# A change to a kernel

A Trainium2 kernel in raw Bass. Each change is traced through the code before it is run; then its result is given, and at the end why.

## The inputs

From the reference program:

~~~python
D_MODEL = 2048
BATCH = 1
SEQ = 256
DEPTH = 1
CHUNK = 64
Q_BLOCK = 128
MIX_WIDTH = D_MODEL
ATTN_WIDTH = MIX_WIDTH // 2
RET_WIDTH = MIX_WIDTH - ATTN_WIDTH
ATTN_HEADS = 8
HEAD_DIM = ATTN_WIDTH // ATTN_HEADS
KV_HEADS = 2
KV_WIDTH = KV_HEADS * HEAD_DIM
IDX_HEADS = 16
IDX_DIM = 64
TOPK_MAX = 256
RET_HEADS = 8
RET_DK = RET_WIDTH // RET_HEADS
RET_DV = RET_WIDTH // RET_HEADS
ROT_BASE = 10000.0
N_GROUPS = 4
EXPERTS_PER_GROUP = 8
N_EXPERTS = N_GROUPS * EXPERTS_PER_GROUP
TOP_EXPERTS = 2
EXPERT_FF = D_MODEL // 4
EPS = 1e-6
IN_SPLITS = (ATTN_WIDTH, KV_WIDTH, KV_WIDTH,
             IDX_HEADS * IDX_DIM, IDX_DIM, IDX_HEADS,
             RET_WIDTH, RET_WIDTH, RET_WIDTH, RET_WIDTH)
IN_WIDTH = sum(IN_SPLITS)
kernel_name = "hybrid_dsa_retention_hmoe"
_drawn_inputs = setup_inputs
def setup_inputs(seed: int = 0) -> dict:
    key = jax.random.key(seed)
    ks = jax.random.split(key, 16)
    f32 = jnp.float32
    def nrm(k, shape, fan_in):
        return jax.random.normal(k, shape, f32) * (fan_in ** -0.5)
    def gain(k, shape):
        return 1.0 + 0.01 * jax.random.normal(k, shape, f32)
    return {
        "x": jax.random.normal(ks[0], (BATCH, SEQ, D_MODEL), f32),
        "norm1_g": gain(ks[1], (DEPTH, D_MODEL)),
        "w_in": nrm(ks[2], (DEPTH, D_MODEL, IN_WIDTH), D_MODEL),
        "q_norm_g": gain(ks[3], (DEPTH, HEAD_DIM)),
        "k_norm_g": gain(ks[4], (DEPTH, HEAD_DIM)),
        "idx_k_ln_w": gain(ks[5], (DEPTH, IDX_DIM)),
        "idx_k_ln_b": 0.01 * jax.random.normal(ks[6], (DEPTH, IDX_DIM), f32),
        "ret_norm_g": gain(ks[7], (DEPTH, RET_WIDTH)),
        "w_out": nrm(ks[8], (DEPTH, MIX_WIDTH, D_MODEL), MIX_WIDTH),
        "norm2_g": gain(ks[9], (DEPTH, D_MODEL)),
        "w_group": nrm(ks[10], (DEPTH, D_MODEL, N_GROUPS), D_MODEL),
        "w_router": nrm(ks[11], (DEPTH, N_GROUPS, D_MODEL, EXPERTS_PER_GROUP), D_MODEL),
        "w1": nrm(ks[12], (DEPTH, N_EXPERTS, D_MODEL, EXPERT_FF), D_MODEL),
        "w3": nrm(ks[13], (DEPTH, N_EXPERTS, D_MODEL, EXPERT_FF), D_MODEL),
        "w2": nrm(ks[14], (DEPTH, N_EXPERTS, EXPERT_FF, D_MODEL), EXPERT_FF),
    }
def setup_inputs(seed=0):
    import zlib
    import numpy as np
    out = dict(_drawn_inputs(seed))
    spreads = {}
    factors = {'q_norm_g': 5.297,
     'k_norm_g': 6.074,
     'idx_k_ln_b': 4.309,
     'ret_norm_g': 4.447,
     'norm2_g': 3.047}
    for name, (base, spread) in spreads.items():
        noise = np.random.default_rng([zlib.crc32(name.encode()), seed]).standard_normal(out[name].shape)
        drawn = base * np.exp(spread * noise) if base else spread * noise
        out[name] = __import__('jax').numpy.asarray(drawn.astype(out[name].dtype))
    for name, factor in factors.items():
        out[name] = (out[name] * factor).astype(out[name].dtype)
    return out
~~~

## The kernel

This version passes the check below. Parts that the changes do not touch are left out, as marked.

~~~python
import math
from contextlib import ExitStack
import numpy as np
import concourse.bass as bass
from concourse import mybir
F32 = mybir.dt.float32
F32R = mybir.dt.float32r
I32 = mybir.dt.int32
U32 = mybir.dt.uint32
ALU = mybir.AluOpType
ACT = mybir.ActivationFunctionType
AX = mybir.AxisListType.X
P = 128
SEQ, D = 256, 2048
TH = SEQ // P
C = D // P
CHUNK = 64
HEADS, HD, KV = 8, 128, 2
IH, ID = 16, 64
TOPK = min(256, SEQ // 4)
GROUPS, PER_GROUP = 4, 8
EXPERTS, FF = 32, 512
J = FF // P
EPS = 1e-6
IN_WIDTH = 1024 + 256 + 256 + 1024 + 64 + 16 + 4 * 1024
AQ, AK, AV, IQ, IK, IW, RQ, RK, RV, RG = 0, 1024, 1280, 1536, 2560, 2624, 2640, 3664, 4688, 5712
NB = 512
BLOCKS = 14
BW = 2 * -(-IN_WIDTH // (2 * BLOCKS))
SLOTS = 64
PAIRS = EXPERTS // 2
PASSES = SEQ // SLOTS
SENT, HIDDEN, OFF = -3.0e38, -1.0e38, -1.0e30
ORDER = [3, 4, 5, 0, 1, 2] + list(range(6, BLOCKS))
BLOCK_UNITS = 8
UNITS = BLOCK_UNITS * BLOCKS
RAW = 4
SPLIT = 4
RING = 12
OUT_CHUNK = 0
MOE_CHUNK = C
PAIR_CHUNKS = 24
IDENT, BEFORE, ONES, COS, SIN, REL, IOTA = 0, 128, 256, 384, 512, 640, 896
CONSTS = IOTA + SEQ
SSQ, RSTD, QKS, QKR, MU, VAR, M8, NEG, SUM, RCP, RETS, RETR, EPS_AT, SSQ2, RSTD2 = (
    0, 2, 4, 24, 44, 48, 52, 68, 84, 100, 116, 132, 148, 150, 154)
LOG_GAMMA = [math.log1p(-2.0 ** (-5 - h)) for h in range(HEADS)]
def chunk_slot(k):
    return (k + 8) % RING
def chunk_landed(k):
    return 16 * (k // RING + 1)
def build(nc, x, norm1_g, w_in, q_norm_g, k_norm_g, idx_k_ln_w, idx_k_ln_b, ret_norm_g, w_out,
          norm2_g, w_group, w_router, w1, w3, w2, consts, out):
    ctx = ExitStack()
    with ctx:
        def sb(name, shape, dt=F32):
            return ctx.enter_context(nc.sbuf_tensor(name, shape, dt))
        def sem(name):
            return ctx.enter_context(nc.semaphore(name))
        base = (nc.sbuf_base + 31) // 32 * 32
        ring = sb("ring", [P, RING, 2048])
        zT_hi, zT_lo, w_hi, w_lo = (
            nc.alloc_sbuf_tensor_at(name, [P, 4096], F32R, offset=base + i * 4 * 4096)
            for i, name in enumerate(("zT_hi", "zT_lo", "w_hi", "w_lo")))
        xs = sb("xs", [P, TH, D])
        flat = sb("flat", [P, TH * IN_WIDTH])
        buf_a = sb("buf_a", [P, 4096])
        buf_b = sb("buf_b", [P, 4096])
        const = sb("const", [P, CONSTS])
        st = sb("st", [P, 160])
        flag = sb("flag", [P, 1], I32)
        idx8 = sb("idx8", [P, TH, 2, 8], U32)
        p_t = sb("p_t", [P, 2, 512])
        ps = ctx.enter_context(nc.psum_tensor("ps", [P, 8, 512], F32))
        proj = flat[:, :].rearrange("p (t n) -> p t n", t=TH)
        ident = const[:, IDENT:IDENT + P]
        before = const[:, BEFORE:BEFORE + P]
        ones = const[:, ONES:ONES + P]
        iota = const[:, IOTA:IOTA + SEQ]
        z = buf_a[:, :].rearrange("p (t n) -> p t n", t=TH)
        zT = buf_b[:, :].rearrange("p (c t) -> p c t", c=C)
        g_row = flat[:, 0:D]
        g2_row = flat[:, RV:RV + D]
        rot = buf_a[:, 0:2048].rearrange("p (a h d) -> p a h d", a=4, h=HEADS)
        sq = buf_a[:, 0:2 * 1280].rearrange("p (t n) -> p t n", t=TH)
        gain_q = buf_a[:, 3328:3456]
        gain_k = buf_a[:, 3456:3584]
        ln_w = buf_a[:, 3584:3648]
        ln_b = buf_a[:, 3648:3712]
        ik_dup = buf_a[:, 3712:3968].rearrange("p (t n) -> p t n", t=TH)
        prob = buf_a[:, 2048:4096].rearrange("p (b h s) -> p b h s", b=4, h=2)
# ... lines 92 to 104 left out
        def mixedT(c, n=1):
            base = (IN_WIDTH if c % 8 >= 4 else 0) + (IQ if c >= HEADS else 0) + (c % 4) * SEQ
            return flat[:, base:base + n * SEQ]
        rb = IN_WIDTH + RV
# ... lines 109 to 123 left out
        posm = flat[:, rb + 1616:rb + 1680].rearrange("p (t e) -> p t e", t=TH)
        h_e = flat[:, 0:2048].rearrange("p (c s) -> p c s", c=C)
        y_sb = flat[:, 2048:4096]
        pick_p = flat[:, 6800:7056].rearrange("p (t e s) -> p t e s", t=TH, e=2)
        gate_p = flat[:, 7056:7312].rearrange("p (t e s) -> p t e s", t=TH, e=2)
        gate_T = flat[:, 7312:7568]
        e_sb = flat[:, 7568:8080]
        hm = flat[:, 8080:8592]
        hm_T = flat[:, 8592:9104].rearrange("p (j s) -> p j s", j=J)
        x_v = x.rearrange("b (t p) d -> (b t) p d", p=P)
        out_v = out.rearrange("b (t p) d -> (b t) p d", p=P)
        w_in_v = w_in.rearrange("l (p c) n -> (l p) c n", c=C)
        w_out_v = w_out.rearrange("l (c p) n -> p (l c) n", p=P)
        w1_v = w1.rearrange("l e (p c) f -> (l e) p (c f)", c=C)
        w3_v = w3.rearrange("l e (p c) f -> (l e) p (c f)", c=C)
        w2_v = w2.rearrange("l e (p j) n -> (l e) p (j n)", j=J)
        landed = [sem(f"landed{i}") for i in range(RING)]
        x_in = [sem("x_in0"), sem("x_in1")]
        const_in, g1_in, gains_in = sem("const_in"), sem("g1_in"), sem("gains_in")
        ret_gain_in, g2_in, router_in = sem("ret_gain_in"), sem("g2_in"), sem("router_in")
        stored = sem("stored")
        ring_used = sem("ring_used")
        raw_landed = [sem(f"raw_landed{i}") for i in range(RAW)]
        hi_done, lo_done = sem("hi_done"), sem("lo_done")
        unit_used = sem("unit_used")
        z_done, z_turned = sem("z_done"), sem("z_turned")
        zT_hi_done, zT_lo_done = sem("zT_hi_done"), sem("zT_lo_done")
        zT_by_act, zT_by_dve = sem("zT_by_act"), sem("zT_by_dve")
        ssq_done, root_done, rstd_ready = sem("ssq_done"), sem("root_done"), sem("rstd_ready")
        evacuated = sem("evacuated")
        qk_ssq, qk_root, qk_done = sem("qk_ssq"), sem("qk_root"), sem("qk_done")
        qk_squared, qk_scaled = sem("qk_squared"), sem("qk_scaled")
        ik_var, ik_root = sem("ik_var"), sem("ik_root")
        eps_set = sem("eps_set")
        index_ready, rotated, silu_exp, silu_done = sem("index_ready"), sem("rotated"), sem("silu_exp"), sem("silu_done")
        bank_full, act_freed, dve_freed = sem("bank_full"), sem("act_freed"), sem("dve_freed")
        relu_read = sem("relu_read")
        scored, exp_done, prob_ready = sem("scored"), sem("exp_done"), sem("prob_ready")
# ... lines 162 to 175 left out
        def s(*us):
            return [("s", u, "dve") for u in us]
        def a(kind, *what):
            return [(kind, w, "act") for w in what]
# ... lines 180 to 188 left out
        def freed(n):
            who = uses[n][2]
            signal = {"act": act_freed, "dve": dve_freed, "inner": inner_ready}[who]
            return signal, sum(1 for w in uses[:n + 1] if w[2] == who)
        def bank(kind, what):
            return ps[:, 4 + number[(kind, what)] % 4, :]
        def zT_part(k):
            return zT[:, k % 4 * 4:k % 4 * 4 + 4, k // 4 * P:(k // 4 + 1) * P]
        def block_cols(pos):
            col = ORDER[pos] * BW
            return col, min(BW, IN_WIDTH - col)
        def unit(u):
            pos, e = u // BLOCK_UNITS, u % BLOCK_UNITS
            return pos, (2 * e, 2 * e + 1), block_cols(pos)[1]
        def split(buf, u):
            return buf[:, (u % SPLIT) * 1024:(u % SPLIT) * 1024 + 2 * unit(u)[2]]
        def raw(u):
            n = 2 * unit(u)[2]
            return ring[:, 8 + u // 2 % RAW, (u % 2) * n:(u % 2 + 1) * n]
        def width(th):
            return (th + 1) * P
        block = ctx.enter_context(nc.Block())
        @block.sync
        def _(sp):
            sp.dma_start(xs[:, 0, :], x_v[0]).then_inc(x_in[0], 16)
            sp.dma_start(xs[:, 1, :], x_v[1]).then_inc(x_in[1], 16)
            for q in range(UNITS // 2):
                if q >= RAW:
                    sp.wait_ge(lo_done, 2 * (q - RAW) + 2)
                at = ring[:, 8 + q % RAW, :]
                cq = q % 4
                col, n = block_cols(q // 4)
                sp.dma_start(at[:, 0:4 * n].rearrange("p (c n) -> p c n", c=4),
                             w_in_v[:, 4 * cq:4 * cq + 4, col:col + n]).then_inc(raw_landed[q % RAW], 16)
            def load(k, dst, src, wait):
                if wait is not None:
                    sp.wait_ge(ring_used, wait)
                sp.dma_start(dst, src).then_inc(landed[chunk_slot(k)], 16)
            for k in range(C):
                slot = chunk_slot(k)
                if k < 4:
                    sp.wait_ge(lo_done, UNITS - 6 + 2 * k)
                elif k == 4:
                    sp.wait_ge(unit_used, UNITS)
                nh, c = k // 8, k % 8 * 2
                load(k, ring[:, slot, :].rearrange("p (c n) -> p c n", c=2),
                     w_out_v[:, c:c + 2, nh * 1024:(nh + 1) * 1024], k - RING + 1 if k >= RING else None)
            def pair(it, number):
                for n in range(PAIR_CHUNKS):
                    k = MOE_CHUNK + n
                    if n < 16:
                        q, m = n // 4, n % 4
                        src = (w1_v if m < 2 else w3_v)[bass.ds(number * 2 + m % 2, 1), :, q * 2048:(q + 1) * 2048]
                    else:
                        q, m = (n - 16) // 2, n % 2
                        src = w2_v[bass.ds(number * 2 + m, 1), :, q * 2048:(q + 1) * 2048]
                    load(k, ring[:, chunk_slot(k), :], src.rearrange("o p n -> (o p) n"),
                         it * PAIR_CHUNKS + (k - RING + 1))
            def store(base):
                for i in range(4):
                    sp.wait_ge(added, base + 2 * i + 2)
                    th, cols = i // 2, slice(i % 2 * 1024, (i % 2 + 1) * 1024)
                    sp.dma_start(out_v[th][:, cols], xs[:, th, cols]).then_inc(stored, 16)
            with sp.Fori(0, PAIRS) as it:
                pair(it, it)
            sp.wait_ge(flag_ready, 1)
            over = sp.value_load(flag[0:1, 0:1], min_val=0, max_val=1)
            with sp.If(over > 0):
                with sp.Fori(1, PASSES) as pass_:
                    with sp.Fori(0, PAIRS) as number:
                        pair(pass_ * PAIRS + number, number)
                store(8 * (PASSES * PAIRS + 1))
            with sp.Else():
                store(8 * (PAIRS + 1))
            sp.wait_ge(stored, 16 * 4)
        @block.gpsimd
        def _(pool):
            pool.dma_start(g_row, norm1_g.partition_broadcast(P).rearrange("p l n -> p (l n)")).then_inc(g1_in, 16)
            pool.dma_start(const[:, :], consts).then_inc(const_in, 16)
            pool.wait_ge(z_turned, 8)
            for dst, src in ((gain_q, q_norm_g), (gain_k, k_norm_g), (ln_w, idx_k_ln_w), (ln_b, idx_k_ln_b)):
                pool.dma_start(dst, src.partition_broadcast(P).rearrange("p l n -> p (l n)")).then_inc(gains_in, 16)
            pool.wait_ge(gains_in, 64)
            for th in range(TH):
                pool.wait_ge(qk_scaled, th + 1)
                a_q = proj[:, th, AQ:AK].rearrange("p (h d) -> p h d", d=HD)
                a_k = proj[:, th, AK:AV].rearrange("p (h d) -> p h d", d=HD)
                pool.tensor_tensor(a_q, a_q, gain_q.unsqueeze(1).broadcast_to([P, HEADS, HD]), ALU.mult)
                pool.tensor_tensor(a_k, a_k, gain_k.unsqueeze(1).broadcast_to([P, KV, HD]), ALU.mult).then_inc(qk_done, 1)
            n = 0
            pool.wait_ge(const_in, 16)
            for part, blocks in ((RQ, 8), (RK, 10)):
                pool.wait_ge(evacuated, 2 * blocks)
                for th in range(TH):
                    v = proj[:, th, part:part + 1024].rearrange("p (h a d) -> p h a d", h=HEADS, a=2)
                    cos = const[:, COS + th * 64:COS + th * 64 + 64].unsqueeze(1).broadcast_to([P, HEADS, 64])
                    sin = const[:, SIN + th * 64:SIN + th * 64 + 64].unsqueeze(1).broadcast_to([P, HEADS, 64])
                    pool.tensor_tensor(rot[:, 0], v[:, :, 0, :], cos, ALU.mult)
                    pool.tensor_tensor(rot[:, 1], v[:, :, 1, :], sin, ALU.mult)
                    pool.tensor_tensor(rot[:, 2], v[:, :, 0, :], sin, ALU.mult)
                    pool.tensor_tensor(rot[:, 3], v[:, :, 1, :], cos, ALU.mult).then_inc(pool_order, 1)
                    n += 1
                    pool.wait_ge(pool_order, n)
                    pool.tensor_tensor(v[:, :, 0, :], rot[:, 0], rot[:, 1], ALU.subtract)
                    pool.tensor_tensor(v[:, :, 1, :], rot[:, 2], rot[:, 3], ALU.add).then_inc(rotated, 1)
                    pool.wait_ge(rotated, n)
            pool.wait_ge(bank_full, number[("o", 7)] + 1)
            pool.dma_start(gain_r, ret_norm_g.partition_broadcast(P).rearrange("p l n -> p (l n)")).then_inc(ret_gain_in, 16)
            pool.wait_ge(ret_ready, 1)
            pool.dma_start(g2_row, norm2_g.partition_broadcast(P).rearrange("p l n -> p (l n)")).then_inc(g2_in, 16)
            pool.dma_start(stage_g, w_group.rearrange("l (p c) g -> (l p) c g", c=C)).then_inc(router_in, 16)
            for g in range(GROUPS):
                pool.dma_start(stage_r[:, g], w_router[0, g].rearrange("(p c) e -> p c e", c=C)).then_inc(router_in, 16)
            pool.wait_ge(logits_done, 1)
            pool.memset(y_sb, 0.0).then_inc(y_ready, 4)
            pool.memset(gate_T, 0.0).then_inc(gate_T_ready, 1)
        @block.scalar
        def _(act):
            def norm_root(dst, src, n, signal):
                nc.scalar.activation(dst, src, ACT.Sqrt, bias=st[:, EPS_AT:EPS_AT + 1], scale=1.0 / n).then_inc(signal, 1)
            act.wait_ge(eps_set, 1)
            for th in range(TH):
                act.wait_ge(x_in[th], 16)
                nc.scalar.activation(buf_b[:, th * D:(th + 1) * D], xs[:, th, :], ACT.Square,
                                     accum_out=st[:, SSQ + th:SSQ + th + 1]).then_inc(ssq_done, 1)
            act.wait_ge(ssq_done, TH)
            norm_root(st[:, RSTD:RSTD + TH], st[:, SSQ:SSQ + TH], D, root_done)
            for k in range(8):
                act.wait_ge(z_turned, k + 1)
                nc.scalar.copy(zT_hi[:, k * 512:(k + 1) * 512], ps[:, k, :]).then_inc(zT_hi_done, 1)
            def round_unit(u):
                act.wait_ge(raw_landed[u // 2 % RAW], 16 * (u // 2 // RAW + 1))
                if u >= SPLIT:
                    act.wait_ge(unit_used, u - SPLIT + 1)
                nc.scalar.copy(split(w_hi, u), raw(u)).then_inc(hi_done, 1)
            def evacuate(pos):
                col, n = block_cols(pos)
                act.wait_ge(unit_used, BLOCK_UNITS * (pos + 1))
                for th in range(TH):
                    nc.scalar.activation(proj[:, th, col:col + n], ps[:, 2 * (pos % 2) + th, 0:n], ACT.Copy,
                                         scale=st[:, RSTD + th:RSTD + th + 1]).then_inc(evacuated, 1)
            def take(kind, what, dst, extra=None, func=None):
                act.wait_ge(bank_full, number[(kind, what)] + 1)
                if extra is not None:
                    act.wait_ge(*extra)
                src = bank(kind, what)
                src = src[:, 0:dst.shape[-1]] if len(dst.shape) == 2 else src
                if func is None:
                    nc.scalar.copy(dst, src).then_inc(act_freed, 1)
                else:
                    nc.scalar.activation(dst, src, func).then_inc(act_freed, 1)
            def flat2(ap):
                return ap.rearrange("p c t -> p (c t)")
            dots = [(th, jj, par) for th, jn in ((0, 2), (1, 4)) for jj in range(jn) for par in range(2)]
            def relus(*ns):
                for n in ns:
                    take("dots", dots[n], relu[:, n % 4, :], (relu_read, n - 3) if n >= 4 else None, ACT.Relu)
            def exps(*us):
                for u in us:
                    th = units[u][0]
                    act.wait_ge(scored, u + 1)
                    for b in range(2):
                        p_u = prob[:, u % 4, b, 0:width(th)]
                        last = nc.scalar.activation(p_u, p_u, ACT.Exp, bias=st[:, NEG + 2 * u + b:NEG + 2 * u + b + 1],
                                                    accum_out=st[:, SUM + 2 * u + b:SUM + 2 * u + b + 1])
                    last.then_inc(exp_done, 1)
            def take_pt(*us):
                for u in us:
                    if u >= 2:
                        act.wait_ge(bank_full, number[("o", u - 2)] + 1)
                    take("pt", u, p_t[:, u % 2, 0:2 * width(units[u][0])])
            def take_o(*us):
                for u in us:
                    th, pr = units[u]
                    act.wait_ge(bank_full, number[("o", u)] + 1)
                    nc.scalar.copy(mixedT(2 * pr, 2).rearrange("p (h t) -> p h t", h=2)[:, :, th * P:(th + 1) * P],
                                   bank("o", u)[:, 0:2 * P].rearrange("p (h t) -> p h t", h=2)).then_inc(act_freed, 1)
            def decays(*hs):
                for hh in hs:
                    if hh >= 4:
                        act.wait_ge(inner_ready, hh - 3)
                    nc.scalar.activation(decay[:, hh % 4, :], const[:, REL:REL + 256], ACT.Exp,
                                         scale=LOG_GAMMA[hh]).then_inc(decay_ready, 1)
            act.wait_ge(rstd_ready, 1)
            for u in range(UNITS):
                round_unit(u)
                if u % BLOCK_UNITS == 3 and u >= BLOCK_UNITS + 3:
                    evacuate(u // BLOCK_UNITS - 1)
                if u == 29:
                    act.wait_ge(ik_var, 1)
                    norm_root(st[:, VAR:VAR + 2], st[:, MU + 2:MU + 4], ID, ik_root)
                if u == 32:
                    take("ik", 0, ikT)
                    for k in range(3):
                        take("iq", k, flat2(iqT[:, 2 * k:2 * k + 2, :]))
                if u == 35:
# ... lines 385 to 396 left out
                if u == 57:
                    act.wait_ge(qk_ssq, 2)
                    norm_root(st[:, QKR:QKR + 20], st[:, QKS:QKS + 20], HD, qk_root)
                if u == 62:
                    take("ak", 0, flat2(akT))
# ... lines 402 to 440 left out
            for th in range(TH):
                nc.scalar.activation(exp_g[:, th, :], proj[:, th, RG:RG + 1024], ACT.Exp, scale=-1.0).then_inc(silu_exp, 1)
            act.wait_ge(ret_ssq, 1)
            norm_root(st[:, RETR:RETR + 16], st[:, RETS:RETS + 16], HD, ret_root)
            for k in range(4):
                take("rt", k, mixedT(HEADS + 2 * k, 2))
            for i in range(4):
                nh, th = i // 2, i % 2
                act.wait_ge(x2_done, 2 * i + 2)
                nc.scalar.activation(buf_b[:, i * 1024:(i + 1) * 1024], xs[:, th, nh * 1024:(nh + 1) * 1024], ACT.Square,
                                     accum_out=st[:, SSQ2 + i:SSQ2 + i + 1]).then_inc(ssq_done, 1)
            act.wait_ge(rstd_ready, 2)
            norm_root(st[:, RSTD2:RSTD2 + TH], st[:, SSQ2:SSQ2 + TH], D, root_done)
            for k in range(0, 8, 2):
                act.wait_ge(z_turned, 8 + k + 1)
                nc.scalar.copy(zT_part(k), ps[:, k, :].rearrange("p (c t) -> p c t", c=4)).then_inc(zT_by_act, 1)
            for th in range(TH):
                act.wait_ge(g_max, th + 1)
# ... lines 459 to 464 left out
            def gathered(g):
                for j in range(4):
                    act.wait_ge(gather_done, g * 4 + (j + 1))
                    nc.scalar.copy(h_e[:, 4 * j:4 * j + 4, :].rearrange("p c s -> p (c s)"),
                                   ps[:, 2 + j % 2, :]).then_inc(h_e_ready, 1)
            act.wait_ge(ring_used, C)
            gathered(0)
            def pair(it, more=True):
                act.wait_ge(ring_used, it * PAIR_CHUNKS + (MOE_CHUNK + 16))
                nc.scalar.activation(e_sb, ps[:, 0, :], ACT.Exp, scale=-1.0).then_inc(e_done, 1)
                if more:
                    gathered(it + 1)
                act.wait_ge(hm_turned, it + 1)
                nc.scalar.copy(hm_T.rearrange("p j s -> p (j s)"), ps[:, 2, :]).then_inc(hm_T_ready, 1)
                act.wait_ge(gate_turned, it + 2)
                nc.scalar.copy(gate_T, ps[:, 3, 0:2 * P]).then_inc(gate_T_ready, 1)
                act.wait_ge(ring_used, it * PAIR_CHUNKS + (MOE_CHUNK + PAIR_CHUNKS))
                for n in range(4):
                    nc.scalar.copy(y_sb[:, n * NB:(n + 1) * NB], ps[:, 4 + n, :]).then_inc(y_ready, 1)
            with act.Fori(0, PAIRS - 1) as it:
                pair(it)
# ... lines 486 to 494 left out
        def _(v):
            order = [0]
            def ordered(ins):
                order[0] += 1
                ins.then_inc(dve_order, 1)
                v.wait_ge(dve_order, order[0])
            V = nc.vector
            V.memset(st[:, EPS_AT:EPS_AT + 1], EPS).then_inc(eps_set, 1)
            def gained(g, th, q0, q1):
                V.tensor_tensor(z[:, th, :].rearrange("p (c q) -> p c q", c=C)[:, :, q0:q1],
                                xs[:, th, 16 * q0:16 * q1].rearrange("p (q c) -> p c q", c=C),
                                g[:, 16 * q0:16 * q1].rearrange("p (q c) -> p c q", c=C), ALU.mult).then_inc(z_done, 1)
            v.wait_ge(g1_in, 16)
            for th in range(TH):
                v.wait_ge(x_in[th], 16)
                gained(g_row, th, 0, P)
            v.wait_ge(root_done, 1)
            V.reciprocal(st[:, RSTD:RSTD + TH], st[:, RSTD:RSTD + TH]).then_inc(rstd_ready, 1)
            for k in range(8):
                v.wait_ge(zT_hi_done, k + 1)
                V.tensor_tensor(zT_lo[:, k * 512:(k + 1) * 512], ps[:, k, :],
                                zT_hi[:, k * 512:(k + 1) * 512].bitcast(F32), ALU.subtract).then_inc(zT_lo_done, 1)
            def rest_unit(u):
                v.wait_ge(hi_done, u + 1)
                V.tensor_tensor(split(w_lo, u), raw(u), split(w_hi, u).bitcast(F32), ALU.subtract).then_inc(lo_done, 1)
            ik = proj[:, :, IK:IK + ID]
            iw = proj[:, :, IW:IW + IH]
            heads = HEADS + KV
            def centre_ik():
                v.wait_ge(evacuated, 6)
                ordered(V.tensor_reduce(st[:, MU:MU + 2], ik, AX, ALU.add))
                ordered(V.tensor_scalar(st[:, MU:MU + 2], st[:, MU:MU + 2], 1.0 / ID, None, ALU.mult))
                ordered(V.tensor_tensor(ik, ik, st[:, MU:MU + 2].unsqueeze(2).broadcast_to([P, TH, ID]), ALU.subtract))
                sq_i = sq[:, 0, 0:TH * ID].rearrange("p (t d) -> p t d", t=TH)
                ordered(V.tensor_tensor(sq_i, ik, ik, ALU.mult))
                V.tensor_reduce(st[:, MU + 2:MU + 4], sq_i, AX, ALU.add).then_inc(ik_var, 1)
                v.wait_ge(ik_var, 1)
                ordered(V.tensor_scalar(iw, iw, IH ** -0.5 * ID ** -0.5, None, ALU.mult))
            def finish_ik():
                v.wait_ge(ik_root, 1)
                v.wait_ge(gains_in, 64)
                ordered(V.reciprocal(st[:, VAR:VAR + 2], st[:, VAR:VAR + 2]))
                for th in range(TH):
                    ordered(V.scalar_tensor_tensor(ik[:, th], ik[:, th], st[:, VAR + th:VAR + th + 1], ln_w,
                                                   ALU.mult, ALU.mult))
                    V.tensor_tensor(ik_dup[:, th, 0:ID], ik[:, th], ln_b, ALU.add)
                    V.tensor_tensor(ik_dup[:, th, ID:2 * ID], ik[:, th], ln_b, ALU.add).then_inc(index_ready, 1)
                ordered(V.memset(score, 0.0))
            def qk_squares(th):
                v.wait_ge(qk_squared, th + 1)
                V.tensor_reduce(st[:, QKS + heads * th:QKS + heads * (th + 1)],
                                sq[:, th, :].rearrange("p (h d) -> p h d", d=HD), AX, ALU.add).then_inc(qk_ssq, 1)
            def qk_scale(th):
                if th == 0:
                    v.wait_ge(qk_root, 1)
                    ordered(V.reciprocal(st[:, QKR:QKR + 20], st[:, QKR:QKR + 20]))
                part = proj[:, th, AQ:AV].rearrange("p (h d) -> p h d", d=HD)
                r = st[:, QKR + heads * th:QKR + heads * (th + 1)]
                V.tensor_tensor(part, part, r.unsqueeze(2).broadcast_to([P, heads, HD]), ALU.mult).then_inc(qk_scaled, 1)
# ... lines 554 to 568 left out
            def hide():
                for th in range(TH):
                    w = width(th)
                    last = V.memset(score[0:CHUNK, th, w - CHUNK:w], HIDDEN)
                ordered(last)
            def choose(rounds):
                for _ in range(rounds):
                    for th in range(TH):
                        last = V.max(st[:, M8 + 8 * th:M8 + 8 * th + 8], score[:, th, 0:width(th)])
                    ordered(last)
                    for th in range(TH):
                        sc = score[:, th, 0:width(th)]
                        last = V.match_replace(sc, st[:, M8 + 8 * th:M8 + 8 * th + 8], sc, SENT)
                    ordered(last)
            def mask():
                for th in range(TH):
                    w = width(th)
                    last = V.tensor_scalar(bias[:, th, 0:w], score[:, th, 0:w], SENT, OFF, ALU.is_gt, ALU.mult)
                ordered(last)
            def scores(*us):
                for u in us:
# ... lines 590 to 599 left out
                    m = st[:, NEG + 2 * u:NEG + 2 * u + 2]
                    ordered(V.tensor_reduce(m, p_u, AX, ALU.max))
                    V.tensor_scalar(m, m, -1.0, None, ALU.mult).then_inc(scored, 1)
            def probs(*us):
                for u in us:
                    w = width(units[u][0])
                    v.wait_ge(exp_done, u + 1)
                    r = st[:, RCP + 2 * u:RCP + 2 * u + 2]
                    ordered(V.reciprocal(r, st[:, SUM + 2 * u:SUM + 2 * u + 2]))
                    p_u = prob[:, u % 4, :, 0:w]
                    V.tensor_tensor(p_u, p_u, r.unsqueeze(2).broadcast_to([P, 2, w]), ALU.mult).then_inc(prob_ready, 1)
            def inners(*hs):
                for hh in hs:
                    v.wait_ge(decay_ready, hh + 1)
                    v.wait_ge(bank_full, number[("rs", hh)] + 1)
                    b = bank("rs", hh)
                    V.scalar_tensor_tensor(inner[:, hh, 0:256], b[:, 0:256], HD ** -0.5, decay[:, hh % 4, 0:256],
                                           ALU.mult, ALU.mult)
                    V.scalar_tensor_tensor(inner[:, hh, 256:384], b[:, 256:384], HD ** -0.5,
                                           decay[:, hh % 4, 0:128], ALU.mult, ALU.mult).then_inc(inner_ready, 1)
            for u in range(UNITS):
                rest_unit(u)
                if u == 28:
                    centre_ik()
                if u == 30:
                    finish_ik()
                if u == 36:
                    index_scores(0, 1)
                if u == 39:
                    index_scores(2, 3, 4, 5)
                if u == 42:
                    index_scores(6, 7, 8, 9)
# ... lines 632 to 700 left out
            second_half(1)
            v.wait_ge(ssq_done, TH + 4)
            V.tensor_tensor(st[:, SSQ2:SSQ2 + TH], st[:, SSQ2:SSQ2 + TH], st[:, SSQ2 + TH:SSQ2 + 2 * TH],
                            ALU.add).then_inc(rstd_ready, 1)
            v.wait_ge(root_done, 2)
            ordered(V.reciprocal(st[:, RSTD2:RSTD2 + TH], st[:, RSTD2:RSTD2 + TH]))
            for k in range(1, 8, 2):
                v.wait_ge(z_turned, 8 + k + 1)
                V.tensor_copy(zT_part(k), ps[:, k, :].rearrange("p (c t) -> p c t", c=4)).then_inc(zT_by_dve, 1)
            v.wait_ge(logits_done, 1)
# ... lines 711 to 763 left out
            def slots(src, g):
                pass_, pr = (g >> 4) & (PASSES - 1), g & (PAIRS - 1)
                it = iota[:, bass.ds(pass_ * SLOTS, SLOTS)].unsqueeze(1).unsqueeze(1).broadcast_to([P, TH, 2, SLOTS])
                col = src[:, :, bass.ds(pr * 2, 2)].unsqueeze(3).broadcast_to([P, TH, 2, SLOTS])
                return it, col
            rstd2 = st[:, RSTD2:RSTD2 + TH].unsqueeze(2).unsqueeze(3).broadcast_to([P, TH, 2, SLOTS])
            def pick_tokens(g):
                it, col = slots(posm, g)
                V.tensor_tensor(pick_p, col, it, ALU.is_equal).then_inc(pick_raw, 1)
                v.wait_ge(pick_raw, g + 1)
                V.tensor_tensor(pick_p, pick_p, rstd2, ALU.mult).then_inc(pick_ready, 1)
            pick_tokens(0)
            def pair(it, more=True):
# ... lines 777 to 787 left out
                v.wait_ge(silu_step, it * 3 + 1)
                V.reciprocal(e_sb, e_sb).then_inc(silu_step, 1)
                v.wait_ge(silu_step, it * 3 + 2)
                V.tensor_tensor(e_sb, e_sb, ps[:, 0, :], ALU.mult).then_inc(silu_step, 1)
# ... lines 792 to 794 left out
            def add_scattered(it):
                for s in range(8):
                    v.wait_ge(scattered, it * 8 + (s + 1))
                    th, n = s // 4, s % 4
                    xo = xs[:, th, n * NB:(n + 1) * NB]
                    V.tensor_tensor(xo, xo, ps[:, 3 - s % 2, :], ALU.add).then_inc(added, 1)
            with v.Fori(0, PAIRS - 1) as it:
# ... lines 802 to 807 left out
                with v.Fori(PAIRS, PASSES * PAIRS - 1) as it:
                    pair(it)
                pair(PASSES * PAIRS - 1, more=False)
                add_scattered(PASSES * PAIRS)
            with v.Else():
                add_scattered(PAIRS)
        @block.tensor
        def _(pe):
            mm = nc.tensor.matmul
            def turn_z():
                for k in range(8):
                    for cc in range(2):
                        for th in range(TH):
                            c = 2 * k + cc
                            last = nc.tensor.transpose(ps[:, k, (2 * cc + th) * P:(2 * cc + th + 1) * P],
                                                       z[:, th, c * P:(c + 1) * P], ident)
                    last.then_inc(z_turned, 1)
            pe.wait_ge(const_in, 16)
            pe.wait_ge(z_done, TH)
            turn_z()
            zh = zT_hi[:, :].rearrange("p (c t) -> p c t", c=C)
            zl = zT_lo[:, :].rearrange("p (c t) -> p c t", c=C)
            def project(u):
                pos, chunks, n = unit(u)
                if pos == 0:
                    pe.wait_ge(zT_lo_done, max(TH, u + 1))
                elif u % BLOCK_UNITS == 0:
                    if pos == 1:
                        pe.wait_ge(zT_lo_done, 4)
                    else:
                        pe.wait_ge(evacuated, TH * (pos - 1))
                pe.wait_ge(lo_done, u + 1)
                for i, c in enumerate(chunks):
                    wh = split(w_hi, u)[:, i * n:(i + 1) * n]
                    wl = split(w_lo, u)[:, i * n:(i + 1) * n]
                    for th in range(TH):
                        b = ps[:, 2 * (pos % 2) + th, 0:n]
                        t = slice(th * P, (th + 1) * P)
                        mm(b, zh[:, c, t], wh, start=(c == 0), stop=False)
                        mm(b, zh[:, c, t], wl, start=False, stop=False)
                        last = mm(b, zl[:, c, t], wh, start=False, stop=(c == C - 1))
                last.then_inc(unit_used, 1)
            def fill(kind, what):
                n = number[(kind, what)]
                if n >= 4:
                    pe.wait_ge(*freed(n - 4))
                return ps[:, 4 + n % 4, :]
            def turn(kind, what, pieces):
                b = fill(kind, what)
                for i, piece in enumerate(pieces):
                    last = nc.tensor.transpose(b[:, i * P:(i + 1) * P], piece, ident)
                last.then_inc(bank_full, 1)
            def head_pair(part, k):
                return [proj[:, th, part + hh * HD:part + (hh + 1) * HD] for hh in (2 * k, 2 * k + 1) for th in range(TH)]
# ... lines 862 to 873 left out
            def scores(*us):
                for u in us:
                    th, pr = units[u]
                    pe.wait_ge(*freed(number[("aq", pr)]))
                    b = fill("s", u)
                    for k in range(2):
                        last = mm(b[:, k * 256:k * 256 + width(th)], aqT[:, 2 * pr + k, th * P:(th + 1) * P],
                                  akT[:, pr // 2, 0:width(th)], start=True, stop=True)
                    last.then_inc(bank_full, 1)
# ... lines 883 to 903 left out
            def ret_scores(*hs):
                for hh in hs:
                    b = fill("rs", hh)
                    mm(b[:, 0:256], rkT[:, hh, 0:P], rqT[:, hh, :], start=True, stop=True)
                    mm(b[:, 256:384], rkT[:, hh, P:2 * P], rqT[:, hh, P:2 * P], start=True, stop=True).then_inc(bank_full, 1)
# ... lines 909 to 977 left out
            for k in range(C):
# ... lines 979 to 986 left out
                for cc in range(2):
                    c = 2 * cp + cc
                    for th in range(TH):
                        for n in range(2):
                            last = mm(ps[:, 4 * nh + 2 * th + n, :], mixedT(c)[:, th * P:(th + 1) * P],
                                      ring[:, slot, cc * 1024 + n * NB:cc * 1024 + (n + 1) * NB],
                                      start=(c == 0), stop=(c == C - 1))
                last.then_inc(ring_used, 1)
            def turn_z2(k):
                th = k // 4
                for cc in range(4):
                    c = k % 4 * 4 + cc
                    last = nc.tensor.transpose(ps[:, k, cc * P:(cc + 1) * P], z[:, th, c * P:(c + 1) * P], ident)
                last.then_inc(z_turned, 1)
            def logits(k):
                th = k // 4
                pe.wait_ge(zT_by_act, k // 2 + 1)
                if k % 2:
                    pe.wait_ge(zT_by_dve, k // 2 + 1)
                for cc in range(4):
                    c = k % 4 * 4 + cc
                    last = mm(ps[:, 0, th * 36:th * 36 + 36], zT[:, c, th * P:(th + 1) * P], gates_w[:, c, :],
                              start=(c == 0), stop=(c == C - 1))
                return last
            pe.wait_ge(z_done, TH + 3)
            pe.wait_ge(x2_done, 8)
            for k in range(4):
                turn_z2(k)
            pe.wait_ge(z_done, TH + 4)
            for k in range(4, 8):
                turn_z2(k)
                logits(k - 4)
            for k in range(4, 8):
                last = logits(k)
            last.then_inc(logits_done, 1)
            pe.wait_ge(sel_ready, 1)
            mm(ps[:, 1, 0:32], before, sel[:, 0, :], start=True, stop=True)
            mm(ps[:, 1, 32:64], ones, sel[:, 0, :], start=True, stop=False)
# ... lines 1025 to 1027 left out
            def gather(g, waits):
                pe.wait_ge(pick_ready, g + 1)
                for j in range(4):
                    waits(j)
                    for c in range(4 * j, 4 * j + 4):
                        for th in range(TH):
                            last = mm(ps[:, 2 + j % 2, (c % 4) * P:(c % 4 + 1) * P], z[:, th, c * P:(c + 1) * P],
                                      pick_p[:, th].rearrange("p e s -> p (e s)"), start=(th == 0), stop=(th == TH - 1))
                    last.then_inc(gather_done, 1)
            def wait_copied(base):
                def waits(j):
                    if j >= 2:
                        pe.wait_ge(h_e_ready, base + (j - 1))
                return waits
            gather(0, wait_copied(0))
            def scatter(it):
                pe.wait_ge(y_ready, it * 4 + 4)
                pe.wait_ge(gate_T_ready, it + 1)
                for s in range(8):
                    if s >= 2:
                        pe.wait_ge(added, it * 8 + (8 + s - 1))
                    th, n = s // 4, s % 4
                    mm(ps[:, 3 - s % 2, :], gate_T[:, th * P:(th + 1) * P], y_sb[:, n * NB:(n + 1) * NB],
                       start=True, stop=True).then_inc(scattered, 1)
            def landed_now(it, n):
                k = MOE_CHUNK + n
                pe.wait_ge(landed[chunk_slot(k)], it * (16 * PAIR_CHUNKS // RING) + chunk_landed(k))
                return ring[:, chunk_slot(k), :]
# ... lines 1056 to 1068 left out
                def waits(j):
                    if j < 2:
                        pe.wait_ge(added, it * 8 + (16 - j))
                    else:
                        pe.wait_ge(h_e_ready, it * 4 + (4 + j - 1))
# ... lines 1074 to 1114 left out
                def waits(j):
                    if j == 0:
                        pe.wait_ge(added, PAIRS * 8 + 8)
                    elif j == 1:
                        pe.wait_ge(gate_T_ready, PAIRS + 1)
                    else:
                        pe.wait_ge(h_e_ready, PAIRS * 4 + (j - 1))
# ... lines 1122 to 1136 left out
    for th in range(TH):
# ... lines 1138 to 1144 left out
NAMES = ["x", "norm1_g", "w_in", "q_norm_g", "k_norm_g", "idx_k_ln_w", "idx_k_ln_b", "ret_norm_g", "w_out",
         "norm2_g", "w_group", "w_router", "w1", "w3", "w2"]
def kernel(**inputs):
# ... lines 1148 to 1152 left out
    args = [nc.dram_tensor(name, a.shape, F32, kind="ExternalInput").ap() for name, a in arrays.items()]
    out = nc.dram_tensor("out_dram", [1, SEQ, D], F32, kind="ExternalOutput").ap()
# ... lines 1155 to 1158 left out
~~~

## The check

Each version is built for the chip and then run in the instruction-level simulator with its race detector on. The run must end, and the outputs must be finite and agree with the reference within bounds. A version can fail by a data race, a semaphore race, a deadlock, NaN or inf, wrong values, a read of memory that it has not written, or a refusal by the build. The simulator fills memory that was never written with NaN and refuses most reads of bytes that still belong to an earlier tile. The race detector takes semaphore waits and drains, with what follows from them, as order. Queue order serves between TensorE's matmuls and transposes, except in the row-tile case below; on another engine it does not order a compute instruction's write after an earlier compute instruction's read, whatever the distance. It also counts as data races, when nothing orders them, two engines on one PSUM bank and 32-partition quadrant, reads included; two matmuls from different row tiles of one tiling mode into one bank and quadrant; and two Pool instructions in which different Q7 cores both read or both write the same 16 partitions, the cores being counted from each operand's start partition. A wait on an engine's compute instruction covers its earlier compute instructions. Most reads of SBUF or PSUM bytes last written under another tensor's name are refused, padding included.

## Change 1, to the kernel above

~~~diff
--- before.py
+++ after.py
@@ -36,6 +36,8 @@
 UNITS = BLOCK_UNITS * BLOCKS
 RAW = 4
 SPLIT = 4
+X_PARTS = 4
+X_COLS = D // X_PARTS
 RING = 12
 OUT_CHUNK = 0
 MOE_CHUNK = C
@@ -71,6 +73,8 @@
         flag = sb("flag", [P, 1], I32)
         idx8 = sb("idx8", [P, TH, 2, 8], U32)
         p_t = sb("p_t", [P, 2, 512])
+        g_rows = sb("g_rows", [C, P])
+        g_col = sb("g_col", [P, C])
         ps = ctx.enter_context(nc.psum_tensor("ps", [P, 8, 512], F32))
         proj = flat[:, :].rearrange("p (t n) -> p t n", t=TH)
         ident = const[:, IDENT:IDENT + P]
@@ -79,7 +83,6 @@
         iota = const[:, IOTA:IOTA + SEQ]
         z = buf_a[:, :].rearrange("p (t n) -> p t n", t=TH)
         zT = buf_b[:, :].rearrange("p (c t) -> p c t", c=C)
-        g_row = flat[:, 0:D]
         g2_row = flat[:, RV:RV + D]
         rot = buf_a[:, 0:2048].rearrange("p (a h d) -> p a h d", a=4, h=HEADS)
         sq = buf_a[:, 0:2 * 1280].rearrange("p (t n) -> p t n", t=TH)
@@ -130,16 +133,17 @@
         e_sb = flat[:, 7568:8080]
         hm = flat[:, 8080:8592]
         hm_T = flat[:, 8592:9104].rearrange("p (j s) -> p j s", j=J)
-        x_v = x.rearrange("b (t p) d -> (b t) p d", p=P)
         out_v = out.rearrange("b (t p) d -> (b t) p d", p=P)
-        w_in_v = w_in.rearrange("l (p c) n -> (l p) c n", c=C)
+        x_t = x.rearrange("b (t p) d -> p (b t) d", p=P)
+        w_in_v = w_in.rearrange("l (c p) n -> p (l c) n", p=P)
         w_out_v = w_out.rearrange("l (c p) n -> p (l c) n", p=P)
         w1_v = w1.rearrange("l e (p c) f -> (l e) p (c f)", c=C)
         w3_v = w3.rearrange("l e (p c) f -> (l e) p (c f)", c=C)
         w2_v = w2.rearrange("l e (p j) n -> (l e) p (j n)", j=J)
         landed = [sem(f"landed{i}") for i in range(RING)]
-        x_in = [sem("x_in0"), sem("x_in1")]
-        const_in, g1_in, gains_in = sem("const_in"), sem("g1_in"), sem("gains_in")
+        x_in = [sem(f"x_in{i}") for i in range(X_PARTS)]
+        ident_in, const_in, g1_in, gains_in = sem("ident_in"), sem("const_in"), sem("g1_in"), sem("gains_in")
+        g_turned, g_ready = sem("g_turned"), sem("g_ready")
         ret_gain_in, g2_in, router_in = sem("ret_gain_in"), sem("g2_in"), sem("router_in")
         stored = sem("stored")
         ring_used = sem("ring_used")
@@ -149,7 +153,7 @@
         z_done, z_turned = sem("z_done"), sem("z_turned")
         zT_hi_done, zT_lo_done = sem("zT_hi_done"), sem("zT_lo_done")
         zT_by_act, zT_by_dve = sem("zT_by_act"), sem("zT_by_dve")
-        ssq_done, root_done, rstd_ready = sem("ssq_done"), sem("root_done"), sem("rstd_ready")
+        warmed, ssq_done, root_done, rstd_ready = sem("warmed"), sem("ssq_done"), sem("root_done"), sem("rstd_ready")
         evacuated = sem("evacuated")
         qk_ssq, qk_root, qk_done = sem("qk_ssq"), sem("qk_root"), sem("qk_done")
         qk_squared, qk_scaled = sem("qk_squared"), sem("qk_scaled")
@@ -210,9 +214,16 @@
         block = ctx.enter_context(nc.Block())
         @block.sync
         def _(sp):
-            sp.dma_start(xs[:, 0, :], x_v[0]).then_inc(x_in[0], 16)
-            sp.dma_start(xs[:, 1, :], x_v[1]).then_inc(x_in[1], 16)
+            def load_x(i):
+                cols = slice(i * X_COLS, (i + 1) * X_COLS)
+                sp.dma_start(xs[:, :, cols], x_t[:, :, cols]).then_inc(x_in[i], 16)
+            load_x(0)
+            sp.dma_start(ident, consts[:, IDENT:IDENT + P]).then_inc(ident_in, 16)
+            sp.dma_start(g_rows[:, :], norm1_g.rearrange("l (c p) -> (l c) p", p=P)).then_inc(g1_in, 16)
             for q in range(UNITS // 2):
+                if q == 1:
+                    for i in range(1, X_PARTS):
+                        load_x(i)
                 if q >= RAW:
                     sp.wait_ge(lo_done, 2 * (q - RAW) + 2)
                 at = ring[:, 8 + q % RAW, :]
@@ -263,11 +274,10 @@
             sp.wait_ge(stored, 16 * 4)
         @block.gpsimd
         def _(pool):
-            pool.dma_start(g_row, norm1_g.partition_broadcast(P).rearrange("p l n -> p (l n)")).then_inc(g1_in, 16)
-            pool.dma_start(const[:, :], consts).then_inc(const_in, 16)
             pool.wait_ge(z_turned, 8)
             for dst, src in ((gain_q, q_norm_g), (gain_k, k_norm_g), (ln_w, idx_k_ln_w), (ln_b, idx_k_ln_b)):
                 pool.dma_start(dst, src.partition_broadcast(P).rearrange("p l n -> p (l n)")).then_inc(gains_in, 16)
+            pool.dma_start(const[:, P:CONSTS], consts[:, P:CONSTS]).then_inc(const_in, 16)
             pool.wait_ge(gains_in, 64)
             for th in range(TH):
                 pool.wait_ge(qk_scaled, th + 1)
@@ -307,15 +317,18 @@
             def norm_root(dst, src, n, signal):
                 nc.scalar.activation(dst, src, ACT.Sqrt, bias=st[:, EPS_AT:EPS_AT + 1], scale=1.0 / n).then_inc(signal, 1)
             act.wait_ge(eps_set, 1)
-            for th in range(TH):
-                act.wait_ge(x_in[th], 16)
+            nc.scalar.activation(st[:, RSTD:RSTD + 1], st[:, EPS_AT:EPS_AT + 1], ACT.Sqrt).then_inc(warmed, 1)
+            act.wait_ge(g_turned, 1)
+            nc.scalar.copy(g_col[:, :], ps[:, 7, 0:C]).then_inc(g_ready, 1)
+            act.wait_ge(g_ready, 1)
+            def round_z(k):
+                act.wait_ge(z_turned, k + 1)
+                for c in (2 * k, 2 * k + 1):
+                    nc.scalar.activation(zT_hi[:, c * 256:(c + 1) * 256], ps[:, k, c % 2 * 256:(c % 2 + 1) * 256],
+                                         ACT.Copy, scale=g_col[:, c:c + 1]).then_inc(zT_hi_done, 1)
+            def square_x(th):
                 nc.scalar.activation(buf_b[:, th * D:(th + 1) * D], xs[:, th, :], ACT.Square,
                                      accum_out=st[:, SSQ + th:SSQ + th + 1]).then_inc(ssq_done, 1)
-            act.wait_ge(ssq_done, TH)
-            norm_root(st[:, RSTD:RSTD + TH], st[:, SSQ:SSQ + TH], D, root_done)
-            for k in range(8):
-                act.wait_ge(z_turned, k + 1)
-                nc.scalar.copy(zT_hi[:, k * 512:(k + 1) * 512], ps[:, k, :]).then_inc(zT_hi_done, 1)
             def round_unit(u):
                 act.wait_ge(raw_landed[u // 2 % RAW], 16 * (u // 2 // RAW + 1))
                 if u >= SPLIT:
@@ -369,9 +382,20 @@
                         act.wait_ge(inner_ready, hh - 3)
                     nc.scalar.activation(decay[:, hh % 4, :], const[:, REL:REL + 256], ACT.Exp,
                                          scale=LOG_GAMMA[hh]).then_inc(decay_ready, 1)
-            act.wait_ge(rstd_ready, 1)
             for u in range(UNITS):
+                if u < 8:
+                    round_z(u)
                 round_unit(u)
+                if u in (5, 6):
+                    for i in range(X_PARTS):
+                        act.wait_ge(x_in[i], 16)
+                    square_x(u - 5)
+                if u == 7:
+                    act.wait_ge(ssq_done, TH)
+                    act.wait_ge(warmed, 1)
+                    norm_root(st[:, RSTD:RSTD + TH], st[:, SSQ:SSQ + TH], D, root_done)
+                if u == 11:
+                    act.wait_ge(rstd_ready, 1)
                 if u % BLOCK_UNITS == 3 and u >= BLOCK_UNITS + 3:
                     evacuate(u // BLOCK_UNITS - 1)
                 if u == 29:
@@ -504,16 +528,13 @@
                 V.tensor_tensor(z[:, th, :].rearrange("p (c q) -> p c q", c=C)[:, :, q0:q1],
                                 xs[:, th, 16 * q0:16 * q1].rearrange("p (q c) -> p c q", c=C),
                                 g[:, 16 * q0:16 * q1].rearrange("p (q c) -> p c q", c=C), ALU.mult).then_inc(z_done, 1)
-            v.wait_ge(g1_in, 16)
-            for th in range(TH):
-                v.wait_ge(x_in[th], 16)
-                gained(g_row, th, 0, P)
-            v.wait_ge(root_done, 1)
-            V.reciprocal(st[:, RSTD:RSTD + TH], st[:, RSTD:RSTD + TH]).then_inc(rstd_ready, 1)
-            for k in range(8):
-                v.wait_ge(zT_hi_done, k + 1)
-                V.tensor_tensor(zT_lo[:, k * 512:(k + 1) * 512], ps[:, k, :],
-                                zT_hi[:, k * 512:(k + 1) * 512].bitcast(F32), ALU.subtract).then_inc(zT_lo_done, 1)
+            v.wait_ge(g_ready, 1)
+            def rest_z(k):
+                for c in (2 * k, 2 * k + 1):
+                    v.wait_ge(zT_hi_done, c + 1)
+                    V.scalar_tensor_tensor(zT_lo[:, c * 256:(c + 1) * 256], ps[:, k, c % 2 * 256:(c % 2 + 1) * 256],
+                                           g_col[:, c:c + 1], zT_hi[:, c * 256:(c + 1) * 256].bitcast(F32),
+                                           ALU.mult, ALU.subtract).then_inc(zT_lo_done, 1)
             def rest_unit(u):
                 v.wait_ge(hi_done, u + 1)
                 V.tensor_tensor(split(w_lo, u), raw(u), split(w_hi, u).bitcast(F32), ALU.subtract).then_inc(lo_done, 1)
@@ -618,7 +639,12 @@
                     V.scalar_tensor_tensor(inner[:, hh, 256:384], b[:, 256:384], HD ** -0.5,
                                            decay[:, hh % 4, 0:128], ALU.mult, ALU.mult).then_inc(inner_ready, 1)
             for u in range(UNITS):
+                if u < 8:
+                    rest_z(u)
                 rest_unit(u)
+                if u == 8:
+                    v.wait_ge(root_done, 1)
+                    V.reciprocal(st[:, RSTD:RSTD + TH], st[:, RSTD:RSTD + TH]).then_inc(rstd_ready, 1)
                 if u == 28:
                     centre_ik()
                 if u == 30:
@@ -814,27 +840,29 @@
         @block.tensor
         def _(pe):
             mm = nc.tensor.matmul
-            def turn_z():
-                for k in range(8):
-                    for cc in range(2):
-                        for th in range(TH):
-                            c = 2 * k + cc
-                            last = nc.tensor.transpose(ps[:, k, (2 * cc + th) * P:(2 * cc + th + 1) * P],
-                                                       z[:, th, c * P:(c + 1) * P], ident)
-                    last.then_inc(z_turned, 1)
-            pe.wait_ge(const_in, 16)
-            pe.wait_ge(z_done, TH)
-            turn_z()
+            def turn_x(k):
+                pe.wait_ge(x_in[k // 2], 16)
+                if k == 7:
+                    pe.wait_ge(g_ready, 1)
+                for cc in range(2):
+                    for th in range(TH):
+                        c = 2 * k + cc
+                        last = nc.tensor.transpose(ps[:, k, (2 * cc + th) * P:(2 * cc + th + 1) * P],
+                                                   xs[:, th, c * P:(c + 1) * P], ident)
+                last.then_inc(z_turned, 1)
+            pe.wait_ge(ident_in, 16)
+            pe.wait_ge(g1_in, 16)
+            nc.tensor.transpose(ps[:, 7, 0:C], g_rows[:, :], const[0:C, IDENT:IDENT + C]).then_inc(g_turned, 1)
+            for k in range(8):
+                turn_x(k)
             zh = zT_hi[:, :].rearrange("p (c t) -> p c t", c=C)
             zl = zT_lo[:, :].rearrange("p (c t) -> p c t", c=C)
             def project(u):
                 pos, chunks, n = unit(u)
                 if pos == 0:
-                    pe.wait_ge(zT_lo_done, max(TH, u + 1))
+                    pe.wait_ge(zT_lo_done, max(4, 2 * u + 2))
                 elif u % BLOCK_UNITS == 0:
-                    if pos == 1:
-                        pe.wait_ge(zT_lo_done, 4)
-                    else:
+                    if pos > 1:
                         pe.wait_ge(evacuated, TH * (pos - 1))
                 pe.wait_ge(lo_done, u + 1)
                 for i, c in enumerate(chunks):
@@ -1008,11 +1036,11 @@
                     last = mm(ps[:, 0, th * 36:th * 36 + 36], zT[:, c, th * P:(th + 1) * P], gates_w[:, c, :],
                               start=(c == 0), stop=(c == C - 1))
                 return last
-            pe.wait_ge(z_done, TH + 3)
+            pe.wait_ge(z_done, 3)
             pe.wait_ge(x2_done, 8)
             for k in range(4):
                 turn_z2(k)
-            pe.wait_ge(z_done, TH + 4)
+            pe.wait_ge(z_done, 4)
             for k in range(4, 8):
                 turn_z2(k)
                 logits(k - 4)
~~~

### Trace

1. The diff, hunk by hunk.
 - New constants are X_PARTS=4 and X_COLS=512.
 - New SBUF tensors are g_rows [16,128] (512 B) and g_col [128,16] (64 B); the view g_row is dropped.
 - x_v becomes x_t, and w_in_v goes from (p c) to (c p).
 - x_in becomes four semaphores. ident_in, g_turned, g_ready and warmed are new.
 - Sync loads x in column quarters: the first, then the identity and the gain rows, and the other three at `q == 1`.
 - Pool loses its first two DMAs and loads const[:, P:] after z_turned 8.
 - ACT gets a warm-up Sqrt, g_col, round_z in halves of a bank, and moved squares and root.
 - DVE loses the gained calls and gets rest_z in half banks and a moved reciprocal.
 - PE gets the gain transpose in bank 7, turn_x from xs, and new counts in project.
 - The z_done waits become 3 and 4.

2. Space. ring 98304, xs 16384, flat 2*6736*4=53888, buf_a and buf_b 32768, const 4608, st 640, flag up to 32, idx8 128, p_t 4096 come to 210848. Adding 576 gives 211424 against about 212992 (208 KiB), which leaves 1568 B. The value of `nc.sbuf_base` is not printed, nor are lines 92 to 104; the printed sum fits.

3. Does the new row order keep the sum over d right? turn_x transposes `xs[:, th, c * P:(c + 1) * P]`, so partition p of chunk c is feature 128c+p. `w_in.rearrange("l (c p) n -> p (l c) n", p=P)` gives the same feature. g_rows[c,p]=g[128c+p], and its transpose against a 16x16 identity puts that at g_col[p,c]. ACT's `scale=g_col[:, c:c + 1]` therefore applies the gain of that feature. Columns c*256.. of zT_hi match `zh` with 256 tokens per chunk, and bank k holds chunk 2k in 0:256 and 2k+1 in 256:512. The arithmetic is consistent.

4. Start-up reads. PE waits ident_in 16 and g1_in 16 before the gain transpose. turn_x(k) waits `x_in[k // 2]`: k=0 and 1 read columns 0:512, k=6 and 7 read 1536:2048, each inside its quarter. Bank 7: the gain transpose writes it, ACT reads it after g_turned, and turn_x(7) waits g_ready 1. ACT itself waits g_ready before using g_col, and DVE does too. These are closed.

5. Warm-up. It reads EPS after eps_set and writes RSTD; the later norm_root waits warmed 1 and ssq_done 2, so that overwrite is ordered. DVE's reciprocal at u=8 waits root_done 1, and ACT waits rstd_ready 1 at u=11 before evacuate(0). Both squares wait for all four x_in semaphores. Closed.

6. Can the loops lock up? ACT at u=4 waits unit_used 1, which needs project(0): zT_lo_done 4 and lo_done 1. Four counts come from rest_z(0) and rest_z(1), fed by round_z(0) and round_z(1), both issued before u=4. At u=7 PE needs zT_lo_done 16, given by rest_z(7), fed by round_z(7), which ACT issues ahead of round_unit(7). DVE's wait for root_done at u=8 follows rest_unit(8); ACT's root at u=7 precedes round_unit(8). There is no cycle.

7. Project banks against turned x. Block 0 writes banks 0 and 1. zT_lo_done 4 covers DVE's reads of c=0..3, and through zT_hi_done ACT's reads of the same chunks. Block 1 writes banks 2 and 3; PE already waited for 16 at u=7, so dropping the old wait for 4 loses nothing.

8. Who reads bank k while both ACT and DVE are rounding? ACT issues, for c in (2k, 2k+1), a read of `ps[:, k, c % 2 * 256:(c % 2 + 1) * 256]` with `.then_inc(zT_hi_done, 1)`. DVE does `v.wait_ge(zT_hi_done, c + 1)` and reads the same bank k. First trip, k=0:
 - ACT c=0 reads bank 0 columns 0:256; zT_hi_done becomes 1.
 - ACT c=1 reads bank 0 columns 256:512, with no wait before it.
 - DVE c=0 passes at zT_hi_done 1 and reads bank 0 columns 0:256.
 ACT's c=1 read and DVE's c=0 read have no wait between them in either direction. ACT's next waits are on raw_landed, z_turned and unit_used; none precedes the c=1 read. DVE's wait for 2 comes only after its c=0 instruction is issued. Both cover all 128 partitions, so they share bank and quadrants. The Trainium skill, page "PSUM — Partial Sum Buffer", says ScalarE-read with VectorE-read on one bank and quadrant collides, even on disjoint columns. The check counts reads too.

9. Is that pair perhaps ordered by something earlier? The removed code copied the whole bank in one ACT instruction, and DVE waited k+1 for it, so ACT was finished with bank k. That cover is lost by the split. Middle trip k=3: DVE c=6 waits 7, while ACT c=7 (increment 8) reads bank 3 unordered. Last trip k=7: DVE c=14 waits 15 against ACT c=15 on bank 7. If DVE happens to lag by some trips the times may not overlap, yet no semaphore makes it so. On trip 0 DVE waits idly at g_ready and then zT_hi_done 1, so it starts just as ACT runs c=1. This is a real conflict.

10. Remaining places. const[:, P:] now lands after z_turned 8, and only Pool visibly waits const_in. `decays` on ACT reads `const[:, REL:REL + 256]`; previously z_turned carried const_in to it through PE. Its call sites are left out (402 to 440), so whether a rotated-derived wait precedes them is not visible. The z_done totals lose the two early increments, and 3 and 4 equal the old TH+3 and TH+4 less TH. The operands of scalar_tensor_tensor are one PSUM tensor, one SBUF tensor and a [P,1] scalar, which is legal.

11. Weighing. Layout, counts, bank reuse by PE and progress hold on the printed lines. The first fault met is on the first rounding trip: ACT's read of the second half of bank 0 beside DVE's read of the first half, unordered and repeated for all eight banks. The possible late const race is of the same class and later. The forecast is a report of a PSUM bank conflict between ScalarE and VectorE.

Verdict before the run: it fails with a data race (chance of passing: 4 in 100).

### Result

The version failed with a data race.

~~~text
PsumBankConflict: PSUM bank conflict (core 0): DVE READ(ps) and the earlier Activation READ(ps) both use PSUM bank 0, partitions 0-31, and nothing orders them: the earlier instruction is Activation instruction #4 and engine DVE is only synchronized with Activation instructions through #3.
Prior Instruction I-590 : ACT Activation out=[dt.float32r@zT_hi_49_set+256:[[4096, 128], [1, 256]]] in=[dt.float32@ps_set+256:[[4096, 128], [1, 256]], 0, dt.float32@g_col_set+1:[[16, 128], [1, 1]], 0] func=ActivationFunctionType.Copy  update:S[zT_hi_done]++1
Current Instruction I-1351 : DVE TensorScalarPtr wait:S[zT_hi_done]>=1 out=[dt.float32r@zT_lo_50_set:[[4096, 128], [1, 256]]] in=[dt.float32@ps_set:[[4096, 128], [1, 256]], dt.float32@g_col_set:[[16, 128], [1, 1]], dt.float32@zT_hi_49_set:[[4096, 128], [1, 256]]] op0=AluOpType.mult reverse0=False op1=AluOpType.subtract reverse1=False apply_transpose=False is_tensor_scalar_addr=False is_scalar_tensor_tensor=True is_tensor_tensor_scan=False negate_second_output=False  update:S[zT_lo_done]++1
~~~

## Trying a fix

Step 8 found it: I-590 is ACT's `c=1` read of `ps_set+256`, I-1351 DVE's `c=0` read under `zT_hi_done` >= 1, which covers Activation #3 but not #4. DVE must wait for both halves. Step 10's lost `const_in` order, likely exposed in `decays`, is restored too.

~~~diff
--- before.py
+++ after.py
@@ -378,4 +378,5 @@
                                    bank("o", u)[:, 0:2 * P].rearrange("p (h t) -> p h t", h=2)).then_inc(act_freed, 1)
             def decays(*hs):
+                act.wait_ge(const_in, 16)
                 for hh in hs:
                     if hh >= 4:
@@ -531,6 +532,6 @@
             v.wait_ge(g_ready, 1)
             def rest_z(k):
+                v.wait_ge(zT_hi_done, 2 * k + 2)
                 for c in (2 * k, 2 * k + 1):
-                    v.wait_ge(zT_hi_done, c + 1)
                     V.scalar_tensor_tensor(zT_lo[:, c * 256:(c + 1) * 256], ps[:, k, c % 2 * 256:(c % 2 + 1) * 256],
                                            g_col[:, c:c + 1], zT_hi[:, c * 256:(c + 1) * 256].bitcast(F32),
~~~

Count 2k+2 is reached only after both ACT reads of bank k, and ACT's next rounding uses another bank. `round_z` waits for nothing from DVE between its halves, so no cycle arises. The `const_in` wait depends on `z_turned` 8 alone and cannot block on `decays`. No space is added. The remaining risk is a left-out reader that relied on the old start-up order, or another hidden fault. Chance of passing: 83 in 100.

The patched version passed the check.

The pass confirms that waiting for `2 * k + 2` cures the bank conflict, which gives up the overlap of ACT's second half with DVE's first in each bank. The `const_in` wait in `decays` is a guess at left-out call sites: it may be more order than needed and was not tested alone. It orders the first `decays` call and the ACT instructions after it; before the change, every ACT instruction from the first rounding of z on was ordered after `const_in`. The patched version was not run on a chip.

## Why change 1 failed

The deciding rule is that ScalarE and VectorE may not use one PSUM bank and quadrant unordered, reads and disjoint columns included; the check states it, as does the Trainium skill's "PSUM — Partial Sum Buffer". Before the change one ACT copy read `ps[:, k, :]`, and DVE's `k + 1` covered it. By that page, overlapping reads raised `PSUM_COLLISION` and mostly returned wrong data. This kernel on a chip: not run.

The trace in hindsight. The forecast before the run was right; steps 8 and 9 decided it, with the right pair, bank and semaphore values. Step 2 rested on the unprinted `nc.sbuf_base` and lines 92 to 104; the built program and the patched version's pass settle that the space is enough. The pass also bears out, for the check, the progress and layout findings of steps 3 to 7. Step 10's question about `decays` stays open on what is printed: the failing run reported another conflict, and the patched version adds a wait there.

To carry over. When one engine's access to a PSUM bank is split into several instructions with a semaphore count each, check that every one of them is ordered, before or after, against each access of the other engine to that bank and quadrant, since unordered reads of disjoint columns there can still collide.
